# A change to a kernel

A Trainium2 kernel in raw Bass. Each change is traced through the code before it is run; then its result is given, and at the end why.

## The inputs

From the reference program:

~~~python
D_MODEL = 1024
BATCH = 1
SEQ = 512
DEPTH = 1
DEC_BATCH = 1
DEC_SEQ = 512
PAST_LEN = 128
GRID_W = 64
HEAD_DIM = 64
N_Q_HEADS = 8
N_KV_HEADS = 2
Q_GROUP = N_Q_HEADS // N_KV_HEADS
ATTN_W = N_Q_HEADS * HEAD_DIM
KV_W = N_KV_HEADS * HEAD_DIM
LRU_W = D_MODEL - ATTN_W
LRU_BLOCKS = 8
LRU_BLOCK_DIM = LRU_W // LRU_BLOCKS
CONV_W = 4
LRU_C = 8.0
N_EXPERTS = 16
EXPERT_CAPACITY_FACTOR = 2
D_EXPERT = D_MODEL
Q_BLOCK = 128
ROPE_THETA = 10000.0
EPS = 1e-6
IN_W = ATTN_W + 2 * KV_W + 2 * LRU_W
kernel_name = "hybrid_gqa_rglru_ec_moe_encoder"
_drawn_inputs = setup_inputs
def setup_inputs(seed: int = 0) -> dict:
    key = jax.random.key(seed)
    ks = jax.random.split(key, 20)
    f32 = jnp.float32
    nrm = lambda k, shape, s: jax.random.normal(k, shape, f32) * s
    u = jax.random.uniform(ks[12], (DEPTH, 2, LRU_W), f32, minval=0.9, maxval=0.999)
    a_base = u ** (1.0 / LRU_C)
    lam = jnp.log(a_base) - jnp.log1p(-a_base)
    return {
        "x_prompt": nrm(ks[0], (BATCH, SEQ, D_MODEL), 1.0),
        "x_sample": nrm(ks[1], (DEC_BATCH, DEC_SEQ, D_MODEL), 1.0),
        "norm1_g": 1.0 + nrm(ks[2], (DEPTH, D_MODEL), 0.02),
        "w_in": nrm(ks[3], (DEPTH, D_MODEL, IN_W), D_MODEL ** -0.5),
        "q_norm_g": 1.0 + nrm(ks[4], (DEPTH, HEAD_DIM), 0.02),
        "k_norm_g": 1.0 + nrm(ks[5], (DEPTH, HEAD_DIM), 0.02),
        "conv_w": nrm(ks[6], (DEPTH, CONV_W, LRU_W), CONV_W ** -0.5),
        "conv_b": nrm(ks[7], (DEPTH, LRU_W), 0.02),
        "lru_w_r": nrm(ks[8], (DEPTH, 2, LRU_BLOCKS, LRU_BLOCK_DIM, LRU_BLOCK_DIM), LRU_BLOCK_DIM ** -0.5),
        "lru_b_r": nrm(ks[9], (DEPTH, 2, LRU_W), 0.02),
        "lru_w_i": nrm(ks[10], (DEPTH, 2, LRU_BLOCKS, LRU_BLOCK_DIM, LRU_BLOCK_DIM), LRU_BLOCK_DIM ** -0.5),
        "lru_b_i": nrm(ks[11], (DEPTH, 2, LRU_W), 0.02),
        "lru_lambda": lam,
        "w_out": nrm(ks[13], (DEPTH, D_MODEL, D_MODEL), D_MODEL ** -0.5),
        "norm2_g": 1.0 + nrm(ks[14], (DEPTH, D_MODEL), 0.02),
        "router_w": nrm(ks[15], (DEPTH, D_MODEL, N_EXPERTS), D_MODEL ** -0.5),
        "exp_w_gate": nrm(ks[16], (DEPTH, N_EXPERTS, D_MODEL, D_EXPERT), D_MODEL ** -0.5),
        "exp_w_up": nrm(ks[17], (DEPTH, N_EXPERTS, D_MODEL, D_EXPERT), D_MODEL ** -0.5),
        "exp_w_down": nrm(ks[18], (DEPTH, N_EXPERTS, D_EXPERT, D_MODEL), D_EXPERT ** -0.5),
    }
def setup_inputs(seed=0):
    import zlib
    import numpy as np
    out = dict(_drawn_inputs(seed))
    spreads = {}
    factors = {'norm1_g': 3.412,
     'q_norm_g': 8.0,
     'k_norm_g': 8.0,
     'lru_b_r': 8.0,
     'lru_b_i': 7.82,
     'norm2_g': 3.828}
    for name, (base, spread) in spreads.items():
        noise = np.random.default_rng([zlib.crc32(name.encode()), seed]).standard_normal(out[name].shape)
        drawn = base * np.exp(spread * noise) if base else spread * noise
        out[name] = __import__('jax').numpy.asarray(drawn.astype(out[name].dtype))
    for name, factor in factors.items():
        out[name] = (out[name] * factor).astype(out[name].dtype)
    return out
~~~

## The kernel

This version passes the check below. Parts that the changes do not touch are left out, as marked.

~~~python
from contextlib import ExitStack
import concourse.bass as bass
from concourse import mybir
F32 = mybir.dt.float32
F32R = mybir.dt.float32r
U32 = mybir.dt.uint32
ALU = mybir.AluOpType
ACT = mybir.ActivationFunctionType
AX_X = mybir.AxisListType.X
P = 128
SEQS = 2
GRID_W = 64
ROPE_THETA = 10000.0
EPS = 1e-6
LRU_C = 8.0
CONV_LEFT = 2
def layer_program(nc, x0, x1, norm1_g, w_in, q_norm_g, k_norm_g, conv_w, conv_b, lru_w_r, lru_b_r,
                  lru_w_i, lru_b_i, lru_lambda, w_out, norm2_g, router_w, w_gate, w_up, w_down,
                  rope_cos, rope_sin, y):
    S, D = x0.shape[1], x0.shape[2]
    T = SEQS * S
    NB = T // P
    BPS = S // P
    KC = D // P
    HD = q_norm_g.shape[1]
    LRU_W = lru_lambda.shape[2]
    CT = LRU_W // P
    ATTN_W = D - LRU_W
    HQ = ATTN_W // HD
    KV_W = (w_in.shape[2] - ATTN_W - 2 * LRU_W) // 2
    QKV = ATTN_W + 2 * KV_W
    TAPS = conv_w.shape[1]
    BD = lru_w_r.shape[3]
    KVH = KV_W // HD
    E = router_w.shape[2]
    CAP = 2 * S // E
    assert SEQS * CAP == P and HD * 2 == P
    h2_rows = nc.dram_tensor("h2_rows", (T, D), F32, kind="Internal").ap()
    GW = 256
    XR0, GATE0 = QKV, QKV + LRU_W
    GROUPS = [("xr", 0, XR0), ("xr", 2, XR0 + GW), ("qkv", 2 * GW, 2 * GW), ("qkv", 0, 0), ("qkv", GW, GW),
              ("gate", 0, GATE0), ("gate", 2, GATE0 + GW)]
    NG = len(GROUPS)
    GATE_G = NG - 2
    JOBS = 4
    ctx = ExitStack()
    sem = lambda name: ctx.enter_context(nc.semaphore(name))
    base = -(-nc.sbuf_base // 64) * 64
    K = 1024
    def at(name, offset, shape, dt):
        return nc.alloc_sbuf_tensor_at(name, shape, dt, offset=base + offset)
# ... lines 52 to 55 left out
    SM = 2560
# ... lines 57 to 62 left out
    V_CONVW, V_CONVB, V_BR, V_BI, V_LAM = 0, 16, 20, 28, 36
# ... lines 64 to 71 left out
    XP = S + TAPS - 1
# ... lines 73 to 93 left out
    VW = (2 * KVH + 1) * HD
    v_hi = at("v_hi", R1 + 80 * K, [P, NB, VW], F32R)
    v_lo = at("v_lo", R1 + 90 * K, [P, NB, VW], F32R)
    QK = ATTN_W + KV_W
    NH = HQ + KVH
# ... lines 99 to 103 left out
    PROB_SLOTS = 10
# ... lines 105 to 119 left out
    QUIET = R1 + 48 * K
# ... lines 121 to 134 left out
    WO_EARLY = 6
# ... lines 136 to 146 left out
    raw_gate = at("raw_gate", RAW0, [P, 4, 2, D], F32)
    raw_down = at("raw_down", R1 + 64 * K, [P, 4, 2, D], F32)
    raw_up = at("raw_up", R1 + 96 * K, [P, 4, 2, D], F32)
    SPLIT = 6
    e_hi = at("e_hi", R1 + 8 * K, [P, SPLIT, D], F32R)
# ... lines 152 to 156 left out
    hid = at("hid", SM + 20 * K, [P, D], F32)
    hidT_hi = at("hidT_hi", SM + 24 * K, [P, KC, P], F32R)
    hidT_lo = at("hidT_lo", SM + 28 * K, [P, KC, P], F32R)
    ys = at("ys", SM + 32 * K, [P, D], F32)
    idx_now = at("idx_now", SM + 36 * K, [P, 4], U32)
    assert RAW0 >= R1 + 128 * K
    assert R3 + 36 * K <= nc.sbuf_usable_end - base, (R3 + 36 * K, nc.sbuf_usable_end - base)
    bank = nc.alloc_psum_tensor("bank", [P, 8, 512], F32)
# ... lines 165 to 193 left out
    xa_loaded = sem("xa_loaded")
    outproj_done, x2_done, sumsq2_done, root2_done, h2_done = (
        sem("outproj_done"), sem("x2_done"), sem("sumsq2_done"), sem("root2_done"), sem("h2_done"))
    x2_stored = [sem(f"x2_stored{i}") for i in range(2)]
    h2_stored = [sem(f"h2_stored{i}") for i in range(2)]
# ... lines 199 to 202 left out
    gate_loaded = [sem(f"gate_loaded{i}") for i in range(4)]
    down_loaded = [sem(f"down_loaded{i}") for i in range(4)]
    up_loaded = [sem(f"up_loaded{i}") for i in range(4)]
    row_hi, row_lo, row_used = sem("row_hi"), sem("row_lo"), sem("row_used")
    idx_copied, xs_loaded, xsT_done, xsT_hi_done, xsT_lo_done = (
        sem("idx_copied"), [sem(f"xs_loaded{i}") for i in range(2)], sem("xsT_done"), sem("xsT_hi_done"), sem("xsT_lo_done"))
    silu_done, hid_done, hidT_done, hidT_hi_done, hidT_lo_done = (
        sem("silu_done"), sem("hid_done"), sem("hidT_done"), sem("hidT_hi_done"), sem("hidT_lo_done"))
    ys_done, scattered, ys_free = sem("ys_done"), sem("scattered"), sem("ys_free")
    gather_ready, scatter_ready = sem("gather_ready"), sem("scatter_ready")
    SEMS_OF = {"xr": xr_out, "gate": gate_out, "qkv": qkv_out}
    def evacuated(g, j):
        kind = GROUPS[g][0]
        before = sum(GROUPS[i][0] == kind for i in range(g))
        return SEMS_OF[kind], JOBS * before + j + 1
    steps = [("sum_squares", 0)]
    for b in range(NB + 1):
        steps.append(("normalise", b))
        if b == BPS - 2:
            steps.append(("split_w", 0))
        if b == BPS - 1:
            steps.append(("vectors",))
        if b in (BPS, BPS + 2):
            steps.append(("project", 0, (b - BPS) // 2))
    steps.append(("softplus",))
    LRU_AT = {}
    for ct in range(CT):
        c = 3 + 4 * ct
        for n, step in ((c + 1, ("gates", ct, 0)), (c + 2, ("gates", ct, 1)), (c + 3, ("decay", ct)),
                        (c + 3, ("conv", ct + 1)), (c + 4, ("scan", ct))):
            if step != ("conv", CT):
                LRU_AT.setdefault(n, []).append(step)
    LRU_AT.setdefault(3, []).append(("conv", 0))
    PREPARE = ("square", "sum", "rstd", "turn", "norm", "hi", "lo")
    PREP_FROM = 4 + 4 * CT
    for b in range(NB):
        LRU_AT.setdefault(PREP_FROM + b // 3, []).append(("square", b))
    for b in range(NB):
        LRU_AT.setdefault(PREP_FROM + b // 3, []).append(("sum", b))
    LRU_AT[PREP_FROM + 2].append(("rstd",))
    for i in range(NB + 1):
        n = PREP_FROM + 3 + i // 2
        if i < NB:
            LRU_AT.setdefault(n, []).append(("turn", i))
        if i:
            b = i - 1
            LRU_AT.setdefault(n, []).append(("norm", b))
            if b < BPS:
                LRU_AT[n].append(("hi", b))
        if 2 <= i <= BPS + 1:
            LRU_AT.setdefault(n, []).append(("lo", i - 2))
    for n in range(NG * JOBS):
        g, j = divmod(n, JOBS)
        if n >= 2:
            steps.append(("project", g, j))
        if n:
            steps.append(("empty", (n - 1) // JOBS, (n - 1) % JOBS))
        if j == 0 and g + 1 < NG:
            steps.append(("split_w", g + 1))
        steps += LRU_AT.pop(n, [])
    steps.append(("empty", NG - 1, JOBS - 1))
    for n in sorted(LRU_AT):
        steps += LRU_AT[n]
    HEADS = SEQS * HQ
    UNITS = HEADS * BPS
    T_LAG, V_LAG = 6, 8
    USES = 3
    attn = [(stage, n) for n in range(USES * BPS) for stage in ("transpose", "out")]
    beside = {1: [("v", 0)]}
    SPLIT_FROM = 34
    for i in range(BPS):
        b = BPS + i
        first = 2 + 7 * i
        beside.setdefault(first, []).append(("hi", b))
        beside.setdefault(first + 1, []).append(("lo", b))
        for j in range(USES):
            beside.setdefault(first + 2 + 2 * j, []).append(("transpose", USES * b + j))
            beside.setdefault(first + 3 + 2 * j, []).append(("out", USES * b + j))
    for u in range(UNITS + V_LAG + 2):
        attn.append(("slot", u))
        attn += beside.get(u, [])
        for stage, late in (("split_hi", 0), ("split_lo", 2)):
            n = u - late - SPLIT_FROM
            if n % 2 == 0 and 0 <= n // 2 < 2 * WO_EARLY:
                attn.append((stage, n // 2))
            if n % 3 == 1 and 0 <= n // 3 < 2 * CT:
                attn.append((stage, 2 * WO_EARLY + n // 3))
        k = u - (UNITS + 2)
        if 0 <= k < WO_EARLY:
            attn.append(("project_out", k))
    def pair_set(b):
        return min(b, BPS)
    def prep_bank(n):
        return 4 + n % 4 if n < USES * BPS else 7
    def prep_free(n):
        return n - 3 if n < USES * BPS else n
    PAIRS_ONE_BANK = 3
    def out_bank(pair):
        return 6 if pair < PAIRS_ONE_BANK or pair % 2 == 0 else 7
    def pair_cols(head):
        kv = head % HQ // (HQ // KVH)
        first = 2 * HD * kv + (HD if head % 2 == 0 else 0)
        return slice(first, first + 2 * HD)
    def v_of(v):
        return v[:, :, HD:HD + 2 * HD * KVH].rearrange("p b (g w) -> p b g w", g=KVH)[:, :, :, 0:HD]
    def v_in(qkv):
        return qkv[:, :, QK:QKV].rearrange("p b (g w) -> p b g w", g=KVH)
    block = ctx.enter_context(nc.Block())
    @block.sync
    def _(sp):
        rows = [(0, conv_w[0].rearrange("t (c p) -> (t c) p", p=P)), (16, conv_b[0].rearrange("(c p) -> c p", p=P)),
                (20, lru_b_r[0].rearrange("d (c p) -> (d c) p", p=P)), (28, lru_b_i[0].rearrange("d (c p) -> (d c) p", p=P)),
                (36, lru_lambda[0].rearrange("d (c p) -> (d c) p", p=P))]
        def load_w(g):
            col = GROUPS[g][2]
            sp.dma_start(w_raw[:, :, :], w_in[0, :, col:col + GW].rearrange("(k p) n -> p k n", p=P)).then_inc(wraw_loaded, 16)
        for b in range(NB):
            src = (x0 if b < BPS else x1)[0, (b % BPS) * P:(b % BPS + 1) * P, :]
            sp.dma_start(x_nat[:, b, :], src).then_inc(x_loaded[b], 16)
            if b == 0:
                sp.dma_start(g1b[:, :], norm1_g[0:1, :].to_broadcast([P, D])).then_inc(g1_loaded, 16)
            if b == 1:
                for at_row, rows_in in rows:
                    sp.dma_start(vec_rows[at_row:at_row + rows_in.shape[0], :], rows_in).then_inc(vec_loaded, 16)
            if b == BPS - 2:
                load_w(0)
        for g in range(1, NG):
            sp.wait_ge(wlo_done, g)
            load_w(g)
        sp.wait_ge(xc_done, CT)
        sp.dma_start(cos_sin[:, 0, :, :], rope_cos.rearrange("(b p) d -> p b d", p=P)).then_inc(tabs_loaded, 16)
        sp.dma_start(cos_sin[:, 1, :, :], rope_sin.rearrange("(b p) d -> p b d", p=P)).then_inc(tabs_loaded, 16)
        for i, g in enumerate((q_norm_g, k_norm_g)):
            sp.dma_start(gains[:, 2 * i, :], g[0:1, :].to_broadcast([P, HD])).then_inc(tabs_loaded, 16)
        def load_wo(k):
            sp.dma_start(wo_raw[k][:, :], w_out[0, k * P:(k + 1) * P, :]).then_inc(wo_loaded[k], 16)
        sp.wait_ge(qk_lo_done, 2 * NB)
        sp.wait_ge(v_lo_done, 1)
        for k in range(3):
            load_wo(k)
        sp.wait_ge(qkT_done, USES * NB)
        for k in range(3, WO_EARLY):
            load_wo(k)
        sp.wait_ge(scores_done, UNITS)
        for k in range(WO_EARLY, KC):
            load_wo(k)
        sp.dma_start(g2b[:, :], norm2_g[0:1, :].to_broadcast([P, D])).then_inc(consts3_loaded, 16)
        sp.dma_start(router[:, :, :], router_w[0].rearrange("(k p) e -> p k e", p=P)).then_inc(consts3_loaded, 16)
        sp.wait_ge(pv_done, UNITS)
        def load(raw, i, w, e, loaded):
            sp.dma_start(raw[:, i, :, :], w[0, e, 2 * i * P:2 * (i + 1) * P, :].rearrange("(r p) n -> p r n", p=P)
                         if isinstance(e, int) else
                         w[0, bass.ds(e, 1), 2 * i * P:2 * (i + 1) * P, :].rearrange("o (r p) n -> p (o r) n", p=P)).then_inc(loaded[i], 16)
        for b in range(NB):
            if b:
                sp.wait_ge(x2_done, b)
            sp.dma_start(x_again[:, :], (x0 if b < BPS else x1)[0, (b % BPS) * P:(b % BPS + 1) * P, :]).then_inc(xa_loaded, 16)
            if b == 0:
                for i in range(4):
                    load(raw_gate, i, w_gate, 0, gate_loaded)
            if b:
                c = b - 1
                sp.dma_start(y[c * P:(c + 1) * P, :], x2[:, c % 2, :]).then_inc(x2_stored[c % 2], 16)
                sp.wait_ge(h2_done, c + 1)
                sp.dma_start(h2_rows[c * P:(c + 1) * P, :], h2[:, c % 2, :]).then_inc(h2_stored[c % 2], 16)
        sp.wait_ge(x2_done, NB)
        sp.dma_start(y[(NB - 1) * P:NB * P, :], x2[:, (NB - 1) % 2, :]).then_inc(x2_stored[(NB - 1) % 2], 16)
        sp.wait_ge(h2_done, NB)
        sp.dma_start(h2_rows[(NB - 1) * P:NB * P, :], h2[:, (NB - 1) % 2, :]).then_inc(h2_stored[(NB - 1) % 2], 16)
        sp.wait_ge(outproj_done, NB)
        for i in range(2):
            sp.wait_ge(x2_stored[i], 16 * (NB // 2))
            sp.wait_ge(h2_stored[i], 16 * (NB // 2))
        sp.wait_ge(h2T_done, 2 * NB)
        for i in range(4):
            load(raw_up, i, w_up, 0, up_loaded)
        for i in range(4):
            load(raw_down, i, w_down, 0, down_loaded)
        def step_loads(e, first=False):
            for i in range(4):
                sp.wait_ge(row_lo, e * 24 + (2 * i + 2))
                load(raw_gate, i, w_gate, e + 1, gate_loaded)
            for i in range(0 if first else 4):
                sp.wait_ge(row_lo, e * 24 + (8 + 2 * i + 2))
                load(raw_down, i, w_down, e, down_loaded)
            for i in range(4):
                sp.wait_ge(row_lo, e * 24 + (16 + 2 * i + 2))
                load(raw_up, i, w_up, e + 1, up_loaded)
        for p in range(2):
            sp.wait_ge(xs_loaded[p], 16)
        step_loads(0, True)
        with sp.Fori(1, E - 1) as e:
            step_loads(e)
        for i in range(4):
            sp.wait_ge(row_lo, (E - 1) * 24 + 8 + 2 * i + 2)
            load(raw_down, i, w_down, E - 1, down_loaded)
    @block.gpsimd
    def _(pool):
        pool.memset(ident[:, :], 0.0).then_inc(ident_zeroed, 1)
        pool.memset(eps, EPS).then_inc(pool_ready, 1)
        pool.memset(bd_raw[:, :, :], 0.0).then_inc(pool_ready, 1)
        pool.memset(xr_pad[:, :, :, 0:CONV_LEFT], 0.0).then_inc(pool_ready, 1)
        pool.memset(xr_pad[:, :, :, CONV_LEFT + S:XP], 0.0).then_inc(pool_ready, 1)
        pool.wait_ge(ident_zeroed, 1)
        pool.affine_select(out=ident[:, :], in_=ident[:, :], compare_op=ALU.not_equal, fill=1.0, base=0,
                           pattern=[[-1, P]], channel_multiplier=1).then_inc(pool_ready, 1)
        pool.wait_ge(tabs_loaded, 4 * 16)
        quarter = HD // 4
        for i in range(2):
            for a in range(4):
                o = a ^ 1
                pool.tensor_copy(gains[:, 2 * i + 1, a * quarter:(a + 1) * quarter],
                                 gains[:, 2 * i, o * quarter:(o + 1) * quarter]).then_inc(tabs_done, 1)
        pool.wait_ge(tabs_done, 8)
        for i in range(2):
            for j in range(2):
                pool.tensor_tensor(tab[:, 2 * i + j, :, :], cos_sin[:, j, :, :],
                                   gains[:, 2 * i + j:2 * i + j + 1, :].to_broadcast([P, BPS, HD]), ALU.mult).then_inc(tabs_done, 1)
        pool.wait_ge(tabs_done, 12)
        pool.tensor_scalar(tab[:, 0:2, :, :], tab[:, 0:2, :, :], HD ** -0.5, 1.0, ALU.mult, ALU.mult).then_inc(tabs_done, 1)
        pool.wait_ge(tabs_done, 13)
        for step in steps:
            kind, arg = step[0], step[1:]
            if kind == "turn":
                b, = arg
                if b == 0:
                    pool.wait_ge(qkv_out, 3 * JOBS)
                    pool.wait_ge(gates_done, 2 * CT)
                if b == 1:
                    pool.wait_ge(scan_done, CT)
                if b >= 2:
                    pool.wait_ge(qk_norm_done, b - 1)
                for i, (c0, h) in enumerate(((0, HQ), (ATTN_W, KVH))):
                    pool.tensor_tensor(turned[b % 2][:, c0:c0 + h * HD].rearrange("p (h d) -> p h d", h=h),
                                       qkv[:, b, c0:c0 + h * HD].rearrange("p (h d) -> p h d", h=h),
                                       tab[:, 2 * i, b % BPS:b % BPS + 1, :].to_broadcast([P, h, HD]), ALU.mult).then_inc(turned_done, 1)
            elif kind == "empty" and GROUPS[arg[0]][0] == "gate":
                g, j = arg
                n = JOBS * (g - GATE_G) + j
                pool.wait_ge(gate_out, n + 1)
# ... lines 443 to 458 left out
        pool.memset(aff_pad[:, :, :], 0.0).then_inc(pad_zeroed, 1)
        pool.wait_ge(outproj_done, NB)
        for j in range(SPLIT):
            pool.wait_ge(row_hi, j + 1)
# ... lines 463 to 475 left out
        def scatter_step(e, copied):
            pool.tensor_copy(idx_now[:, 2:3], idx_all[:, bass.ds(e, 1)] if not isinstance(e, int) else idx_all[:, e:e + 1]).then_inc(idx_copied, 1)
            pool.wait_ge(idx_copied, copied)
            pool.wait_ge(ys_done, e + 2)
            pool.sem_inc(scatter_ready, 1)
            pool.indirect_dma_start(y, bass.IndirectOffsetOnAxis(ap=idx_now[:, 2:3], axis=0), ys[:, :], None, compute_op=ALU.add).then_inc(scattered, 16)
            pool.wait_ge(scattered, e * 16 + 16)
            pool.sem_inc(ys_free, 1)
# ... lines 484 to 497 left out
    def _(act):
        def load_bd(ct):
            for d in range(2):
                for m, w in enumerate((lru_w_r, lru_w_i)):
                    for n in range(P // BD):
                        act.dma_start(bd_raw[n * BD:(n + 1) * BD, 2 * d + m, n * BD:(n + 1) * BD],
                                      w[0, d, ct * (P // BD) + n, :, :]).then_inc(bd_loaded, 16)
# ... lines 505 to 607 left out
        def split_wo_hi(k, half):
            cols = slice(half * D // 2, (half + 1) * D // 2)
            act.wait_ge(wo_loaded[k], 16)
            act.activation(wo_hi[k][:, cols], wo_raw[k][:, cols], ACT.Copy).then_inc(wo_hi_done, 1)
# ... lines 612 to 668 left out
                c = b - 1
                for h in range(2):
                    act.wait_ge(h2T_done, 2 * c + h + 1)
                    if c >= 2:
                        act.wait_ge(logits_done, c - 1)
                    act.activation(h2T[:, c % 2, 4 * h:4 * h + 4, :], bank[:, 4 + h, :].rearrange("p (k t) -> p k t", k=4),
                                   ACT.Copy).then_inc(h2T_out, 1)
        act.wait_ge(aff_shifted, 1)
        act.activation(aff_e[:, :, :], aff_e[:, :, :], ACT.Exp).then_inc(aff_exp_done, 1)
        def hi_row(first, m, raw, loaded, value, j, inc=1):
            row = first + (8 * m + j)
            act.wait_ge(loaded[j // 2], value)
            if not (isinstance(row, int) and row < SPLIT):
                act.wait_ge(row_used, first + (8 * m + j - SPLIT + 1) if 8 * m + j - SPLIT + 1 >= 0 else first - (SPLIT - 1 - 8 * m - j))
            act.activation(e_hi[:, (8 * m + j) % SPLIT, :], raw[:, j // 2, j % 2, :], ACT.Copy).then_inc(row_hi, inc)
        def turn_hi(out, done, count, out_done):
            for h in range(2):
                act.wait_ge(done, count + (h + 1))
                act.activation(out[:, 4 * h:4 * h + 4, :], bank[:, 6 + h, :].rearrange("p (k t) -> p k t", k=4), ACT.Copy).then_inc(out_done, 1)
        def silu_of(e, used):
            act.wait_ge(row_used, used)
            act.activation(silu[:, :], bank[:, 0:2, :].rearrange("p a b -> p (a b)"), ACT.Silu).then_inc(silu_done, 1)
        def results(e):
            act.wait_ge(ys_free, e + 1)
            act.activation(ys[:, :], bank[:, 4:6, :].rearrange("p a b -> p (a b)"), ACT.Copy,
                           scale=gate_all[:, e:e + 1] if isinstance(e, int) else gate_all[:, bass.ds(e, 1)]).then_inc(ys_done, 1)
        def step_hi(e, parity):
            n = (e + 1) * 24
            for j in range(8):
                hi_row(n, 0, raw_gate, gate_loaded, (e + 2) * 16, j)
            turn_hi(hidT_hi, hidT_done, e * 2, hidT_hi_done)
            for j in range(8):
                hi_row(n, 1, raw_down, down_loaded, (e + 1) * 16, j)
                if j == 5:
                    act.wait_ge(hid_done, e + 1)
                    silu_of(e + 1, n + 8)
            return n
        act.sem_inc(ys_done, 1)
        act.wait_ge(outproj_done, NB)
        for j in range(SPLIT):
            hi_row(0, 0, raw_gate, gate_loaded, 16, j)
        turn_hi(xsT_hi[:, 0, :, :], xsT_done, 0, xsT_hi_done)
        for j in range(SPLIT, 8):
            hi_row(0, 0, raw_gate, gate_loaded, 16, j, 9 if j == 7 else 1)
        turn_hi(xsT_hi[:, 1, :, :], xsT_done, 2, xsT_hi_done)
        for j in range(8):
            hi_row(0, 2, raw_up, up_loaded, 16, j)
            if j == 4:
                silu_of(0, 16)
        def step_act(e, parity, more):
            n = step_hi(e, parity)
            if more:
                turn_hi(xsT_hi[:, parity, :, :], xsT_done, (e + 2) * 2, xsT_hi_done)
            for j in range(8):
                hi_row(n, 2, raw_up, up_loaded, (e + 2) * 16, j)
                if j == 5:
                    act.wait_ge(row_used, n + 16)
                    results(e)
        with act.Fori(0, (E - 2) // 2) as pair:
            e = pair * 2
            step_act(e, 0, True)
            step_act(e + 1, 1, True)
        step_act(E - 2, 0, False)
        turn_hi(hidT_hi, hidT_done, 2 * (E - 1), hidT_hi_done)
        for j in range(8):
            hi_row(24 * E - 8, 1, raw_down, down_loaded, 16 * E, j)
        act.wait_ge(row_used, 24 * E + 8)
        results(E - 1)
    @block.tensor
    def _(pe):
        def product(out, l_hi, l_lo, r_hi, r_lo, first, last):
            pe.matmul(out, l_hi, r_hi, start=first, stop=False)
            pe.matmul(out, l_hi, r_lo, start=False, stop=False)
            return pe.matmul(out, l_lo, r_hi, start=False, stop=last)
        pe.wait_ge(pool_ready, 5)
        for step in steps:
            kind, arg = step[0], step[1:]
            if kind == "normalise":
                b, = arg
                if b == NB:
                    continue
                pe.wait_ge(xn_ready, b + 1)
                if b >= 2:
                    pe.wait_ge(ht_lo_done, 2 * (b - 1))
                for h in range(2):
                    for k in range(4):
                        ins = pe.transpose(bank[:, 4 + 2 * (b % 2) + h, k * P:(k + 1) * P],
                                           x_norm[:, b % 2, (4 * h + k) * P:(4 * h + k + 1) * P], ident[:, :])
                    ins.then_inc(xt_done, 1)
            elif kind == "vectors":
                pe.wait_ge(vec_loaded, 5 * 16)
                pe.transpose(bank[:, 0, 0:44], vec_rows[:, :], ident[0:44, 0:44]).then_inc(vec_t, 1)
                pe.wait_ge(vec_copied, 1)
            elif kind == "project":
                g, j = arg
                what, c0, _ = GROUPS[g]
                if g == 0 and j % 2 == 0:
                    pe.wait_ge(ht_lo_done, BPS * (j + 2))
                if j == 0:
                    pe.wait_ge(wlo_done, g + 1)
                if g:
                    pe.wait_ge(*evacuated(g - 1, j))
                wh, wl = w_hi[:, g % 2, :, :], w_lo[:, g % 2, :, :]
                if what == "qkv":
                    for i in range(2):
                        tok = slice((2 * j + i) * P, (2 * j + i + 1) * P)
                        for k in range(KC):
                            ins = product(bank[:, j, i * GW:(i + 1) * GW], hT_hi[:, k, tok], hT_lo[:, k, tok],
                                          wh[:, k, :], wl[:, k, :], k == 0, k == KC - 1)
                else:
                    ch = slice((j % 2) * P, (j % 2 + 1) * P)
                    tok = slice((j // 2) * S, (j // 2 + 1) * S)
                    for k in range(KC):
                        ins = product(bank[:, j, :], wh[:, k, ch], wl[:, k, ch], hT_hi[:, k, tok], hT_lo[:, k, tok],
                                      k == 0, k == KC - 1)
                ins.then_inc(proj_done, 1)
            elif kind == "gates":
                ct, d = arg
                pe.wait_ge(bd_lo_done, ct + 1)
                pe.wait_ge(xc_lo_done, ct + 1)
                if ct or d:
                    pe.wait_ge(sigm_done, 4 * ct + 2 * d)
                for m in range(2):
                    for s in range(SEQS):
                        tok = slice(s * S, (s + 1) * S)
                        ins = product(bank[:, 4 + 2 * m + s, :], bd_hi[:, 2 * d + m, :], bd_lo[:, 2 * d + m, :],
                                      xc_hi[:, tok], xc_lo[ct][:, tok], True, True)
                ins.then_inc(gates_done, 1)
        def transposes(out_bank, pieces, done):
            for i, piece in enumerate(pieces):
                ins = pe.transpose(bank[:, out_bank, i * P:(i + 1) * P], piece, ident[:, :])
            ins.then_inc(done, 1)
# ... lines 801 to 857 left out
        for b in range(NB + 2):
            if b < NB:
# ... lines 860 to 864 left out
                for k in range(0 if b else WO_EARLY, KC):
                    ins = project_out(b, k)
                ins.then_inc(outproj_done, 1)
            c = b - 2
            if 0 <= c < NB:
# ... lines 870 to 878 left out
                for h in range(2):
                    if c:
                        pe.wait_ge(h2T_out, 2 * (c - 1) + h + 1)
                    transposes(4 + h, [h2[:, c % 2, (4 * h + i) * P:(4 * h + i + 1) * P] for i in range(4)], h2T_done)
        pe.wait_ge(aff_done, 1)
        for b in range(BPS):
            ins = pe.transpose(bank[0:48, 6, b * P:(b + 1) * P], aff_pad[:, b, :], ident[:, :])
        ins.then_inc(affT_done, 1)
        pe.wait_ge(stacked_done, 1)
        for i in range(2):
            ins = pe.transpose(bank[:, 5, i * E:(i + 1) * E], stacked[:, i, :], ident[0:E, 0:E])
        ins.then_inc(stackedT_done, 1)
        def rows(first, m, first_bank, l_hi, l_lo, between, inc_last=1):
            for j in range(8):
                if j in between:
                    between[j]()
                pe.wait_ge(row_lo, first + (8 * m + j + 1))
                slot = (8 * m + j) % SPLIT
                for h in range(2):
                    cols = slice(h * 512, (h + 1) * 512)
                    ins = product(bank[:, first_bank + h, :], l_hi[:, j, :], l_lo[:, j, :], e_hi[:, slot, cols], e_lo[:, slot, cols],
                                  j == 0, j == 7)
                ins.then_inc(row_used, inc_last if j == 7 else 1)
        def turn_tokens(loaded, parity):
            pe.wait_ge(xs_loaded[parity], loaded)
            for h in range(2):
                transposes(6 + h, [xs[:, parity, (4 * h + i) * P:(4 * h + i + 1) * P] for i in range(4)], xsT_done)
        def turn_hidden(e):
            pe.wait_ge(hid_done, e + 1)
            for h in range(2):
                transposes(6 + h, [hid[:, (4 * h + i) * P:(4 * h + i + 1) * P] for i in range(4)], hidT_done)
        pe.wait_ge(routed, 2)
        turn_tokens(16, 0)
        pe.wait_ge(xsT_lo_done, 2)
        def tokens_1():
            turn_tokens(16, 1)
        rows(0, 0, 0, xsT_hi[:, 0, :, :], xsT_lo[:, 0, :, :], {6: tokens_1}, 9)
        rows(0, 2, 2, xsT_hi[:, 0, :, :], xsT_lo[:, 0, :, :], {})
        def step_pe(e, parity, more):
            n = (e + 1) * 24
            other = 1 - parity
            def hidden():
                pe.wait_ge(xsT_lo_done, e * 2 + 4)
                turn_hidden(e)
            def tokens():
                turn_tokens(tokens_at(e, parity), parity)
            pe.wait_ge(xsT_lo_done, e * 2 + 4)
            pe.wait_ge(silu_done, e + 1)
            rows(n, 0, 0, xsT_hi[:, other, :, :], xsT_lo[:, other, :, :], {6: hidden})
            pe.wait_ge(hidT_lo_done, e * 2 + 2)
            pe.wait_ge(ys_done, e + 1)
            rows(n, 1, 4, hidT_hi, hidT_lo, {4: tokens} if more else {})
            rows(n, 2, 2, xsT_hi[:, other, :, :], xsT_lo[:, other, :, :], {})
        def tokens_at(e, parity):
            return (e - parity) * 8 + 32
        with pe.Fori(0, (E - 2) // 2) as pair:
            e = pair * 2
            step_pe(e, 0, True)
            step_pe(e + 1, 1, True)
        step_pe(E - 2, 0, False)
        turn_hidden(E - 1)
        pe.wait_ge(hidT_lo_done, 2 * E)
        pe.wait_ge(ys_done, E)
        rows(24 * E - 8, 1, 4, hidT_hi, hidT_lo, {})
    @block.vector
    def _(dve):
        own = [0]
        def link(ins):
            own[0] += 1
            ins.then_inc(dve_step, 1)
            dve.wait_ge(dve_step, own[0])
        def newton(rstd, mean_sq, tmp):
            link(dve.tensor_tensor(tmp, rstd, rstd, ALU.mult))
            link(dve.tensor_tensor(tmp, tmp, mean_sq, ALU.mult))
            link(dve.tensor_scalar(tmp, tmp, -0.5, 1.5, ALU.mult, ALU.add))
            return dve.tensor_tensor(rstd, rstd, tmp, ALU.mult)
        def prepare(kind, n=0):
            quarter = HD // 4
            if kind == "sum":
                dve.wait_ge(qk_sq_done, n + 1)
                dve.tensor_reduce(qk_stat[:, 0, n * NH:(n + 1) * NH], qk_sq[:, n % 2, :].rearrange("p (h d) -> p h d", h=NH),
                                  AX_X, ALU.add).then_inc(qk_sum_done, 1)
            elif kind == "rstd":
                dve.wait_ge(qk_sum_done, NB)
                dve.tensor_scalar(qk_stat[:, 1, :], qk_stat[:, 0, :], 1.0 / HD, EPS, ALU.mult, ALU.add)
                dve.wait_ge(qk_root_done, 1)
                link(dve.reciprocal(qk_stat[:, 3, :], qk_stat[:, 2, :]))
                newton(qk_stat[:, 3, :], qk_stat[:, 1, :], qk_stat[:, 2, :]).then_inc(qk_rstd_done, 1)
            elif kind == "turn":
                b = n
                if b == 0:
                    dve.wait_ge(tabs_done, 13)
                    dve.wait_ge(gates_done, 2 * CT)
                for i, (c0, h) in enumerate(((0, HQ), (ATTN_W, KVH))):
                    for a in range(2):
                        src = qkv[:, b, c0:c0 + h * HD].rearrange("p (h a o d) -> p h a o d", h=h, a=2, o=2)[:, :, a, ::-1, :]
                        out = swapped[b % 2][:, c0:c0 + h * HD].rearrange("p (h a o d) -> p h a o d", h=h, a=2, o=2)[:, :, a, :, :]
                        sin = tab[:, 2 * i + 1, b % BPS:b % BPS + 1, a * 2 * quarter:(a + 1) * 2 * quarter].rearrange(
                            "p b (o d) -> p b o d", o=2).to_broadcast([P, h, 2, quarter])
                        ins = dve.tensor_tensor(out, src, sin, ALU.mult)
                ins.then_inc(swapped_done, 1)
            elif kind == "norm":
                b = n
                dve.wait_ge(turned_done, 2 * (b + 1))
                dve.wait_ge(swapped_done, b + 1)
                link(dve.tensor_tensor(turned[b % 2][:, :], turned[b % 2][:, :], swapped[b % 2][:, :], ALU.add))
                dve.wait_ge(qk_rstd_done, 1)
                dve.tensor_tensor(qkv[:, b, 0:QK].rearrange("p (h d) -> p h d", h=NH), turned[b % 2][:, :].rearrange("p (h d) -> p h d", h=NH),
                                  qk_stat[:, 3, b * NH:(b + 1) * NH].unsqueeze(2).to_broadcast([P, NH, HD]),
                                  ALU.mult).then_inc(qk_norm_done, 1)
            elif kind == "lo":
                b, i = n, pair_set(n)
                qn = qkv[:, b, 0:QK].rearrange("p (h d) -> p h d", h=NH)
                dve.wait_ge(qk_norm_done, b + 1)
                dve.wait_ge(qk_hi_done, b + 1)
                dve.tensor_tensor(q_pair[i][:, :, 1, :].bitcast(F32R), qn[:, 0:HQ, :], q_pair[i][:, :, 0, :], ALU.subtract).then_inc(qk_lo_done, 1)
                for copy in range(2):
                    ins = dve.tensor_tensor(k_pair[i][:, :, 1, copy, :].bitcast(F32R), qn[:, HQ:NH, :], k_pair[i][:, :, 0, 0, :], ALU.subtract)
                ins.then_inc(qk_lo_done, 1)
        dve.wait_ge(g1_loaded, 16)
        for step in steps:
            kind, arg = step[0], step[1:]
            if kind == "normalise":
                b, = arg
                if b < NB:
                    dve.wait_ge(root_ready, b + 1)
                    dve.reciprocal(rstd1[:, b:b + 1], root1[:, b:b + 1]).then_inc(rstd_ready, 1)
# ... lines 1006 to 1091 left out
        def split_wo_lo(k, half):
            cols = slice(half * D // 2, (half + 1) * D // 2)
            dve.wait_ge(wo_hi_done, 2 * k + half + 1)
            dve.tensor_tensor(wo_lo[k][:, cols], wo_raw[k][:, cols], wo_hi[k][:, cols].bitcast(F32), ALU.subtract).then_inc(wo_lo_done, 1)
# ... lines 1096 to 1125 left out
        for b in range(NB):
            dve.wait_ge(outproj_done, b + 1)
            dve.wait_ge(xa_loaded, 16 * (b + 1))
            if b >= 2:
# ... lines 1130 to 1148 left out
        link(dve.tensor_reduce(aff_stat[:, 1, :], aff_e[:, :, :], AX_X, ALU.add))
        link(dve.reciprocal(aff_stat[:, 2, :], aff_stat[:, 1, :]))
        dve.wait_ge(pad_zeroed, 1)
        for s in range(SEQS):
            blocks = slice(s * BPS, (s + 1) * BPS)
            ins = dve.tensor_tensor(aff_pad[:, :, 32 * s:32 * s + E], aff_e[:, blocks, :],
                                    spread(aff_stat[:, 2, :])[:, blocks, :], ALU.mult)
        ins.then_inc(aff_done, 1)
        dve.wait_ge(affT_done, 1)
        dve.wait_ge(outproj_done, NB)
        link(dve.tensor_copy(aff_work[:, 0, :], bank[0:48, 6, :]))
        for r in range(CAP // 8):
            now, then = aff_work[:, r % 2, :], aff_work[:, (r + 1) % 2, :]
            eight = slice(8 * r, 8 * r + 8)
            link(dve.max(top_val[:, eight], now))
            link(dve.max_index(top_idx[:, eight], top_val[:, eight], now))
            if r < CAP // 8 - 1:
                link(dve.match_replace(then, top_val[:, eight], now, -1.0))
        link(dve.tensor_copy(stacked[:, 0, 0:CAP], top_idx[0:E, :]))
        dve.tensor_scalar(stacked[:, 0, CAP:P], top_idx[32:32 + E, :], float(S), None, ALU.add)
        dve.tensor_copy(stacked[:, 1, 0:CAP], top_val[0:E, :])
        dve.tensor_copy(stacked[:, 1, CAP:P], top_val[32:32 + E, :]).then_inc(stacked_done, 1)
        dve.wait_ge(stackedT_done, 1)
        dve.tensor_copy(idx_all[:, :], bank[:, 5, 0:E]).then_inc(routed, 1)
        dve.tensor_copy(gate_all[:, :], bank[:, 5, E:2 * E]).then_inc(routed, 1)
        def lo_row(first, m, raw, j, inc=1):
            slot = (8 * m + j) % SPLIT
            dve.wait_ge(row_hi, first + (8 * m + j + 1))
            dve.tensor_tensor(e_lo[:, slot, :], raw[:, j // 2, j % 2, :], e_hi[:, slot, :].bitcast(F32), ALU.subtract).then_inc(row_lo, inc)
        def turn_lo(out, hi, hi_done, count, done):
            for h in range(2):
                dve.wait_ge(hi_done, count + (h + 1))
                dve.tensor_tensor(out[:, 4 * h:4 * h + 4, :], bank[:, 6 + h, :].rearrange("p (k t) -> p k t", k=4),
                                  hi[:, 4 * h:4 * h + 4, :].bitcast(F32), ALU.subtract).then_inc(done, 1)
        def hidden(e):
            dve.wait_ge(row_used, e * 24 + 24)
            dve.wait_ge(silu_done, e + 1)
            dve.tensor_tensor(hid[:, :], bank[:, 2:4, :].rearrange("p a b -> p (a b)"), silu[:, :], ALU.mult).then_inc(hid_done, 1)
        turn_lo(xsT_lo[:, 0, :, :], xsT_hi[:, 0, :, :], xsT_hi_done, 0, xsT_lo_done)
        dve.wait_ge(row_lo, SPLIT)
        for j in range(SPLIT, 8):
            lo_row(0, 0, raw_gate, j, 9 if j == 7 else 1)
        turn_lo(xsT_lo[:, 1, :, :], xsT_hi[:, 1, :, :], xsT_hi_done, 2, xsT_lo_done)
        for j in range(8):
            lo_row(0, 2, raw_up, j)
        def step_dve(e, parity, more):
            n = (e + 1) * 24
            for j in range(8):
                lo_row(n, 0, raw_gate, j)
                if j == 3:
                    hidden(e)
            turn_lo(hidT_lo, hidT_hi, hidT_hi_done, e * 2, hidT_lo_done)
            for j in range(8):
                lo_row(n, 1, raw_down, j)
            if more:
                turn_lo(xsT_lo[:, parity, :, :], xsT_hi[:, parity, :, :], xsT_hi_done, (e + 2) * 2, xsT_lo_done)
            for j in range(8):
                lo_row(n, 2, raw_up, j)
        with dve.Fori(0, (E - 2) // 2) as pair:
            e = pair * 2
            step_dve(e, 0, True)
            step_dve(e + 1, 1, True)
        step_dve(E - 2, 0, False)
        hidden(E - 1)
        turn_lo(hidT_lo, hidT_hi, hidT_hi_done, 2 * (E - 1), hidT_lo_done)
        for j in range(8):
            lo_row(24 * E - 8, 1, raw_down, j)
    ctx.close()
_INS = ["x_prompt", "x_sample", "norm1_g", "w_in", "q_norm_g", "k_norm_g", "conv_w", "conv_b", "lru_w_r", "lru_b_r",
        "lru_w_i", "lru_b_i", "lru_lambda", "w_out", "norm2_g", "router_w", "exp_w_gate", "exp_w_up", "exp_w_down"]
def rope_tables(S, head_dim):
    import numpy as np
    pos = np.arange(S)
    axis_dim = head_dim // 2
    inv_freq = (np.float32(ROPE_THETA) ** (-np.arange(0, axis_dim, 2, dtype=np.float32) / np.float32(axis_dim))).astype(np.float32)
    row = (pos // GRID_W).astype(np.float32)[:, None] * inv_freq
    col = (pos % GRID_W).astype(np.float32)[:, None] * inv_freq
    cos = np.concatenate([np.cos(row), np.cos(row), np.cos(col), np.cos(col)], axis=1).astype(np.float32)
    sin = np.concatenate([-np.sin(row), np.sin(row), -np.sin(col), np.sin(col)], axis=1).astype(np.float32)
    return cos, sin
def kernel(**inputs):
    import numpy as np
    import concourse.bacc as bacc
    from concourse.bass_utils import run_bass_kernel_spmd
    nc = bacc.Bacc("TRN2", target_bir_lowering=False, num_devices=1)
    arrays, args = {}, []
    S, D = inputs["x_prompt"].shape[1:]
    cos, sin = rope_tables(S, inputs["q_norm_g"].shape[1])
    given = {name: np.ascontiguousarray(inputs[name]) for name in _INS} | {"rope_cos": cos, "rope_sin": sin}
    for name, a in given.items():
        arrays[f"in_{name}_dram"] = a
        args.append(nc.dram_tensor(f"in_{name}_dram", a.shape, mybir.dt.from_np(a.dtype), kind="ExternalInput").ap())
    args.append(nc.dram_tensor("y_dram", (SEQS * S, D), F32, kind="ExternalOutput").ap())
    layer_program(nc, *args)
    y = run_bass_kernel_spmd(nc, [arrays], core_ids=[0]).results[0]["y_dram"].reshape(SEQS, 1, S, D)
    return y[0], y[1]
~~~

## The check

Each version is built for the chip and then run in the instruction-level simulator with its race detector on. The run must end, and the outputs must be finite and agree with the reference within bounds. A version can fail by a data race, a semaphore race, a deadlock, NaN or inf, wrong values, a read of memory that it has not written, or a refusal by the build. The simulator fills memory that was never written with NaN and refuses most reads of bytes that still belong to an earlier tile. The race detector takes semaphore waits and drains, with what follows from them, as order. Queue order serves between TensorE's matmuls and transposes, except in the row-tile case below; on another engine it does not order a compute instruction's write after an earlier compute instruction's read, whatever the distance. It also counts as data races, when nothing orders them, two engines on one PSUM bank and 32-partition quadrant, reads included; two matmuls from different row tiles of one tiling mode into one bank and quadrant; and two Pool instructions in which different Q7 cores both read or both write the same 16 partitions, the cores being counted from each operand's start partition. A wait on an engine's compute instruction covers its earlier compute instructions. Most reads of SBUF or PSUM bytes last written under another tensor's name are refused, padding included.

## Change 1, to the kernel above

~~~diff
--- before.py
+++ after.py
@@ -268,7 +268,7 @@
     T_LAG, V_LAG = 6, 8
     USES = 3
     attn = [(stage, n) for n in range(USES * BPS) for stage in ("transpose", "out")]
-    beside = {1: [("v", 0)]}
+    beside = {3: [("v", 0)]}
     SPLIT_FROM = 34
     for i in range(BPS):
         b = BPS + i
@@ -365,18 +365,21 @@
                 sp.dma_start(y[c * P:(c + 1) * P, :], x2[:, c % 2, :]).then_inc(x2_stored[c % 2], 16)
                 sp.wait_ge(h2_done, c + 1)
                 sp.dma_start(h2_rows[c * P:(c + 1) * P, :], h2[:, c % 2, :]).then_inc(h2_stored[c % 2], 16)
+        sp.wait_ge(outproj_done, NB)
+        for i in range(1, 4):
+            load(raw_up, i, w_up, 0, up_loaded)
+        for i in range(2):
+            load(raw_down, i, w_down, 0, down_loaded)
         sp.wait_ge(x2_done, NB)
         sp.dma_start(y[(NB - 1) * P:NB * P, :], x2[:, (NB - 1) % 2, :]).then_inc(x2_stored[(NB - 1) % 2], 16)
         sp.wait_ge(h2_done, NB)
         sp.dma_start(h2_rows[(NB - 1) * P:NB * P, :], h2[:, (NB - 1) % 2, :]).then_inc(h2_stored[(NB - 1) % 2], 16)
-        sp.wait_ge(outproj_done, NB)
         for i in range(2):
             sp.wait_ge(x2_stored[i], 16 * (NB // 2))
             sp.wait_ge(h2_stored[i], 16 * (NB // 2))
         sp.wait_ge(h2T_done, 2 * NB)
-        for i in range(4):
-            load(raw_up, i, w_up, 0, up_loaded)
-        for i in range(4):
+        load(raw_up, 0, w_up, 0, up_loaded)
+        for i in range(2, 4):
             load(raw_down, i, w_down, 0, down_loaded)
         def step_loads(e, first=False):
             for i in range(4):
@@ -729,9 +732,11 @@
             step_act(e, 0, True)
             step_act(e + 1, 1, True)
         step_act(E - 2, 0, False)
+        for j in range(2):
+            hi_row(24 * E, 0, raw_down, down_loaded, 16 * E, j)
         turn_hi(hidT_hi, hidT_done, 2 * (E - 1), hidT_hi_done)
-        for j in range(8):
-            hi_row(24 * E - 8, 1, raw_down, down_loaded, 16 * E, j)
+        for j in range(2, 8):
+            hi_row(24 * E, 0, raw_down, down_loaded, 16 * E, j)
         act.wait_ge(row_used, 24 * E + 8)
         results(E - 1)
     @block.tensor
@@ -939,7 +944,7 @@
         turn_hidden(E - 1)
         pe.wait_ge(hidT_lo_done, 2 * E)
         pe.wait_ge(ys_done, E)
-        rows(24 * E - 8, 1, 4, hidT_hi, hidT_lo, {})
+        rows(24 * E, 0, 4, hidT_hi, hidT_lo, {})
     @block.vector
     def _(dve):
         own = [0]
@@ -1209,10 +1214,12 @@
             step_dve(e, 0, True)
             step_dve(e + 1, 1, True)
         step_dve(E - 2, 0, False)
+        for j in range(2):
+            lo_row(24 * E, 0, raw_down, j)
         hidden(E - 1)
         turn_lo(hidT_lo, hidT_hi, hidT_hi_done, 2 * (E - 1), hidT_lo_done)
-        for j in range(8):
-            lo_row(24 * E - 8, 1, raw_down, j)
+        for j in range(2, 8):
+            lo_row(24 * E, 0, raw_down, j)
     ctx.close()
 _INS = ["x_prompt", "x_sample", "norm1_g", "w_in", "q_norm_g", "k_norm_g", "conv_w", "conv_b", "lru_w_r", "lru_b_r",
         "lru_w_i", "lru_b_i", "lru_lambda", "w_out", "norm2_g", "router_w", "exp_w_gate", "exp_w_up", "exp_w_down"]
~~~

### Trace

1. The diff, hunk by hunk.
 - `beside = {3: [("v", 0)]}`: the v split moves from attention slot 1 to slot 3. It touches `v_hi`, `v_lo` and `v_lo_done`.
 - SP, before the expert loop: `raw_up` 1..3 and `raw_down` 0..1 load after `outproj_done` = NB, ahead of the last x2 and h2 stores. `raw_up` 0 and `raw_down` 2..3 stay behind the old waits.
 - ACT, PE and DVE tails: the last down rows are numbered from `first = 24E, m = 0`. ACT and DVE do two of them before the hidden turn. This touches `e_hi`, `e_lo`, `row_hi`, `row_lo`, `row_used` and banks 4..7.

2. Constants: S=512, D=1024, T=1024, NB=8, BPS=4, KC=8, E=16, HD=64, KVH=2, SPLIT=6, VW=320, UNITS=64.

3. Does key 3 of `beside` lose an entry? For i=0, `first = 2`, so `setdefault(3, [])` returns the existing list and appends `("lo", 4)`. Slot 3 becomes v, then lo 4. Later entries stay at 4 to 9, so nothing is lost.

4. Is v too late for its consumer? `V_LAG = 8` puts the first PV stage at slot 8, and the v stage is traced at slot 3. ACT and DVE reach slot 3 without needing a PV result, so no cycle appears. The bodies of the v stage and of the slot stage are left out. The source, `qkv`, must survive anyway: `lo` for block 7 reads it at slot 2+21+1 = 24. SP still has `sp.wait_ge(v_lo_done, 1)` before `load_wo`, so the first wo loads cannot pass the later v.

5. Early loads, in bytes. One i of a raw buffer is 2·1024·4 = 8 KiB. `raw_down` 0..1 covers R1+64K..80K, and `raw_up` 1..3 covers R1+104K..128K. The late parts, `raw_down` 2..3 and `raw_up` 0, cover R1+80K..104K. `v_hi` is 8·320·4 = 10 KiB at R1+80K and `v_lo` ends at R1+100K, so both lie wholly in the late range.

6. Who else lives in the early ranges? The declarations of x2, h2, x_again, h2T, wo and the router are left out. The old code loaded all of R1+64K..128K after `outproj_done`, the x2 and h2 stores and `h2T_done`. Anything in use later than that had to lie elsewhere already. The open case is a buffer used between the last projection and those waits: x2, h2, x_again or g2b. Two x2 slots and two h2 slots are 16 KiB, and x_again and g2b add 8 KiB. That is 24 KiB, exactly the size of the late range; the placement itself is not printed. Operands of the output projection are closed by `sp.wait_ge(outproj_done, NB)`, and `pv_done` was waited for earlier. No printed line puts a live buffer in the early ranges.

7. Can the earlier `outproj_done` wait hang SP? When it is reached, SP has issued the x_again load for b=7 and the x2 and h2 stores for c=6. The projection of block 7 comes before the x2 of block 7, whose store SP issues afterwards. Bank reuse can ask for earlier x2 blocks, and their inputs are loaded. `project_out` is partly left out, but an older x2 needs nothing behind the moved wait.

8. Do the loads' semaphores still count right? Each i has its own `up_loaded[i]` and `down_loaded[i]`, each rising 16 once here. The Trainium skill's DMA page warns that two DMAs in flight on one semaphore confuse a wait; here the next load to the same i waits for `row_lo` of the rows that consumed this one.

9. Did other work take its order from the old position? A scatter into y must follow the last x2 stores. `hi_row(0, 2, raw_up, up_loaded, 16, 0)` waits for `up_loaded[0]`, whose load is still issued after both `x2_stored` waits. The first results need those up rows, so the chain remains even if the unseen gather waits add nothing.

10. Tail numbering. Old: `first = 24E-8, m = 1` gives row 24E+j in slot (8+j)%6 = 2,3,4,5,0,1,2,3. New: row 24E+j in slot j%6 = 0,1,2,3,4,5,0,1. ACT, DVE and PE all use first 24E and m 0, so slots and counts agree. With E=16 the rows are 384..391.

11. Are `row_used` totals right at 384? `rows(0,0)` gives 7+9 = 16 and `rows(0,2)` brings 24. Fifteen steps of 24 reach 384. The same 9 is on `row_hi` and `row_lo`: the Pool/ACT first rows reach 6, then 1 and 9 make 16, then 24, then 384.

12. Is slot 0 free when ACT writes row 384 before the turn? j=0 gives -5 <0, so the wait is `first - 5` = 379: rows up to 378 used. Row 378 has slot 378%6 = 0, the previous holder. j=1 waits for 380, row 379, slot 1. j=5 waits for 384, row 383, slot 5. j=6 waits for 385, row 384, slot 0. The old slot numbers would have been two off here, needing row 380 for slot 2; the renumbering is what makes the early rows safe.

13. `e_lo` slots: `lo_row` waits for `row_hi` 385, and that increment follows ACT's `row_used` wait, so PE's read of the old `e_lo` slot is ordered too. `e_lo` in slot 0 is free by the same row 378.

14. Is `raw_down` filled? Loads of slot i: one for expert 0, fourteen in `Fori(1, 15)`, and one last make 16, or 256 = 16·E. The last load waits for `row_lo` 360+8+2i+2, rows of step E-2, which precede the tail. It does not wait on row 384.

15. Deadlock in the new tail order? ACT needs `row_used` 380, which comes from PE's up rows of step 14, whose `row_lo` DVE gives in `step_dve`. ACT posts `row_hi` 386; DVE does two lo rows, then `hidden(15)` on `row_used` 384 and `silu_done` 16, given in `step_hi(14)`. PE transposes on `hid_done` 16, ACT turns, DVE turns, PE passes `hidT_lo_done` 32. ACT's j=6 then waits for 385, after PE's row 384. No loop closes.

16. Banks: the hidden product reads banks 2..3 after 384 rows; transposes write 6..7; DVE reads bank 6+h only after `hi_done`. Rows write 4..5 after `ys_done` = 16, that is 1 plus results 0..14. Per the Trainium skill's PSUM page two engines must not meet in one bank and quadrant, and these waits separate them. Results(15) waits for 392, which row 391 delivers.

17. The tail closes on its counts, and the v move keeps its consumer five slots away. The riskiest new access is the early DMA into R1+64K..80K and R1+104K..128K; `sp.wait_ge(outproj_done, NB)` closes it for projection operands, while the hidden placement of x2 and h2 is the remaining doubt. The forecast is a pass.

Verdict before the run: it passes the check (chance of passing: 82 in 100).

### Result

The version passed the check.

## Why change 1 passed

A near version failed with a data race:

~~~text
RaceCondition: Single-core race (core 0)
WRITE(e_hi_156) without proper synchronization with prior op READ(e_hi_156) which is PE instruction #4794, but this WRITE is only synchronized with PE instructions through #4785.
Prior Instruction I-5943 :  PE Matmult out=[dt.float32@bank_set+1024:[[4096, 128], [1, 512]]] in=[dt.float32r@e_hi_156_set+2048:[[6144, 128], [1, 512]], dt.float32r@xsT_lo_160_set+1536:[[2048, 128], [1, 128]]] start_tensor_calc=False stop_tensor_calc=False tile_size=(128, 128) tile_position=(0, 0) 
[cut]
~~~

From that version to this one:

~~~diff
--- before.py
+++ after.py
@@ -734,8 +734,8 @@
         step_act(E - 2, 0, False)
         for j in range(2):
-            hi_row(24 * E - 8, 1, raw_down, down_loaded, 16 * E, j)
+            hi_row(24 * E, 0, raw_down, down_loaded, 16 * E, j)
         turn_hi(hidT_hi, hidT_done, 2 * (E - 1), hidT_hi_done)
         for j in range(2, 8):
-            hi_row(24 * E - 8, 1, raw_down, down_loaded, 16 * E, j)
+            hi_row(24 * E, 0, raw_down, down_loaded, 16 * E, j)
         act.wait_ge(row_used, 24 * E + 8)
         results(E - 1)
@@ -945,5 +945,5 @@
         pe.wait_ge(hidT_lo_done, 2 * E)
         pe.wait_ge(ys_done, E)
-        rows(24 * E - 8, 1, 4, hidT_hi, hidT_lo, {})
+        rows(24 * E, 0, 4, hidT_hi, hidT_lo, {})
     @block.vector
     def _(dve):
@@ -1216,9 +1216,9 @@
         step_dve(E - 2, 0, False)
         for j in range(2):
-            lo_row(24 * E - 8, 1, raw_down, j)
+            lo_row(24 * E, 0, raw_down, j)
         hidden(E - 1)
         turn_lo(hidT_lo, hidT_hi, hidT_hi_done, 2 * (E - 1), hidT_lo_done)
         for j in range(2, 8):
-            lo_row(24 * E - 8, 1, raw_down, j)
+            lo_row(24 * E, 0, raw_down, j)
     ctx.close()
 _INS = ["x_prompt", "x_sample", "norm1_g", "w_in", "q_norm_g", "k_norm_g", "conv_w", "conv_b", "lru_w_r", "lru_b_r",
~~~

The tail is the easiest place to break. ACT now writes two rows into `e_hi` before the turn, so the wait on `hidT_done`, given by PE after its last up row, no longer protects them. In the kernel before the change, `turn_hi(hidT_hi, hidT_done, 2 * (E - 1), hidT_hi_done)` stood before all eight.

The rule comes from the code: where no earlier wait already covers it, the `row_used` wait in `hi_row` must cover the last row that held the slot, and slots follow `(8 * m + j) % SPLIT`. The up rows 376..383 sit in slots 4,5,0,1,2,3,4,5. With `24 * E, 0`, row 384 takes slot 0 and waits for 379, so row 378 is done. Row 385 takes slot 1 and waits for 380, so row 379 is done.

With `24 * E - 8, 1`, row 384 took slot 2 but still waited for 379, while slot 2's holder, row 380, needs 381. The message fits: `e_hi_156_set+2048` is slot 2, and `xsT_lo_160_set+1536` is parity 1, j=4, which is row 380. Six matmuls of row 379 and three of row 380 make the nine from #4785 to #4794. The writer is likely ACT's first tail row, since its id is not printed. PE and DVE use the same numbering, so all three agree on slots.

On a chip. No chip run of this version is shown, and a pass in the simulator leaves that open.

The trace in hindsight. The forecast was right. Step 12 decided it: it derived the waits 379 and 380 against holders 378 and 379, and said the old numbering would need row 380 for slot 2, which is the row in the near version's message. Step 13 carried the order on to `e_lo`.

Steps 4 and 6 rested on left-out lines: the attention stages' bodies and where x2, h2, x_again and g2b lie. The 24 KiB match in step 6 was a guess. The pass settles both doubts for the simulator: no refused access or race came from the later v or from the early `raw_up` and `raw_down` loads.

To carry over. When rows of a slot ring are moved ahead of a wait that covered all earlier rows, recompute for each moved row its slot, that slot's last holder, and the count its own wait demands. A restart of the numbering that is not a multiple of the ring size breaks the match.
